# Double-width Strassen-Winograd block products for the gate and FF1 pairs, with FF1 pairs interleaved into the FF2 chunks

A Trainium2 kernel in Tile, reviewed for correctness before it was run.

## The reference

~~~python
import jax, jax.numpy as jnp
from jax import lax
import numpy as np
D_MODEL = 1024
BATCH = 1
SEQ = 512
DEPTH = 1
CHUNK = 64
SG_BLOCK = 128
A_WIDTH = 1024
A_GROUPS = 8
A_GROUP_DIM = A_WIDTH // A_GROUPS
B_WIDTH = 1024
B_GROUPS = 8
CONV_WIDTH = 3
D_FF = 4 * D_MODEL
N_BRANCHES = 2
EPS = 1e-6
IN_COLS = 2 * A_WIDTH + 3 * B_WIDTH + N_BRANCHES * D_MODEL
kernel_name = "hybrid_sgmlp_shortconv_gated_block"
def rmsnorm(x, g):
    xf = x.astype(jnp.float32)
    y = xf * lax.rsqrt(jnp.mean(xf * xf, axis=-1, keepdims=True) + EPS)
    return (y * g.astype(jnp.float32)).astype(x.dtype)
def chunk_mask():
    c = jnp.arange(SG_BLOCK) // CHUNK
    return c[None, :] <= c[:, None]
def spatial_gating(u, v, w_s, b_s):
    bsz, s, _ = v.shape
    vb = v.reshape(bsz, s // SG_BLOCK, SG_BLOCK, A_GROUPS, A_GROUP_DIM)
    w = jnp.where(chunk_mask()[None], w_s, jnp.zeros_like(w_s))
    mixed = jnp.einsum('gij,bnjgc->bnigc', w, vb) + b_s.T[None, None, :, :, None]
    return u * mixed.reshape(bsz, s, A_WIDTH)
def causal_dwconv(z, w):
    s = z.shape[1]
    zp = jnp.pad(z, ((0, 0), (CONV_WIDTH - 1, 0), (0, 0)))
    y = w[0] * zp[:, 0:s]
    for k in range(1, CONV_WIDTH):
        y = y + w[k] * zp[:, k:k + s]
    return y
def setup_inputs(seed: int = 0) -> dict:
    key = jax.random.key(seed)
    ks = jax.random.split(key, 16)
    f32 = jnp.float32
    nrm = lambda k, shape, scale: jax.random.normal(k, shape, f32) * scale
    return {
        "x": nrm(ks[0], (BATCH, SEQ, D_MODEL), 1.0),
        "norm_mix_g": 1.0 + nrm(ks[1], (DEPTH, D_MODEL), 0.1),
        "w_in": nrm(ks[2], (DEPTH, D_MODEL, IN_COLS), D_MODEL ** -0.5),
        "b_gate": nrm(ks[3], (DEPTH, N_BRANCHES * D_MODEL), 0.01),
        "norm_v_g": 1.0 + nrm(ks[4], (DEPTH, A_WIDTH), 0.1),
        "w_s": nrm(ks[5], (DEPTH, A_GROUPS, SG_BLOCK, SG_BLOCK), SG_BLOCK ** -0.5),
        "b_s": 1.0 + nrm(ks[6], (DEPTH, A_GROUPS, SG_BLOCK), 0.1),
        "conv_w": nrm(ks[7], (DEPTH, CONV_WIDTH, B_WIDTH), CONV_WIDTH ** -0.5),
        "w_proj_a": nrm(ks[8], (DEPTH, A_WIDTH, D_MODEL), A_WIDTH ** -0.5),
        "w_proj_b": nrm(ks[9], (DEPTH, B_WIDTH, D_MODEL), B_WIDTH ** -0.5),
        "w_out": nrm(ks[10], (DEPTH, D_MODEL, D_MODEL), D_MODEL ** -0.5),
        "norm_ff_g": 1.0 + nrm(ks[11], (DEPTH, D_MODEL), 0.1),
        "w_ff1": nrm(ks[12], (DEPTH, D_MODEL, D_FF), D_MODEL ** -0.5),
        "w_ff2": nrm(ks[13], (DEPTH, D_FF, D_MODEL), D_FF ** -0.5),
        "norm_final_g": 1.0 + nrm(ks[14], (D_MODEL,), 0.1),
    }
def reference(x, norm_mix_g, w_in, b_gate, norm_v_g, w_s, b_s, conv_w, w_proj_a, w_proj_b,
              w_out, norm_ff_g, w_ff1, w_ff2, norm_final_g):
    split_at = [A_WIDTH, 2 * A_WIDTH, 2 * A_WIDTH + B_WIDTH, 2 * A_WIDTH + 2 * B_WIDTH,
                2 * A_WIDTH + 3 * B_WIDTH, 2 * A_WIDTH + 3 * B_WIDTH + D_MODEL]
    for l in range(DEPTH):
        h = rmsnorm(x, norm_mix_g[l])
        proj = jnp.einsum('bsd,dc->bsc', h, w_in[l])
        u, v, bg, cg, xs, ga, gb = jnp.split(proj, split_at, axis=-1)
        ga = ga + b_gate[l, :D_MODEL]
        gb = gb + b_gate[l, D_MODEL:]
        u = jax.nn.gelu(u, approximate=False)
        v = rmsnorm(jax.nn.gelu(v, approximate=False), norm_v_g[l])
        a = spatial_gating(u, v, w_s[l], b_s[l])
        c = bg * causal_dwconv(cg * xs, conv_w[l])
        m = (jax.nn.sigmoid(ga) * jnp.einsum('bsc,cd->bsd', a, w_proj_a[l])
             + jax.nn.sigmoid(gb) * jnp.einsum('bsc,cd->bsd', c, w_proj_b[l]))
        x = x + jnp.einsum('bsd,de->bse', m, w_out[l])
        hf = rmsnorm(x, norm_ff_g[l])
        z = jax.nn.relu(jnp.einsum('bsd,df->bsf', hf, w_ff1[l]))
        x = x + jnp.einsum('bsf,fd->bsd', z * z, w_ff2[l])
    return rmsnorm(x, norm_final_g)
_drawn_inputs = setup_inputs
def setup_inputs(seed=0):
    import zlib
    import numpy as np
    out = dict(_drawn_inputs(seed))
    spreads = {}
    factors = {'b_gate': 23.823}
    for name, (base, spread) in spreads.items():
        noise = np.random.default_rng([zlib.crc32(name.encode()), seed]).standard_normal(out[name].shape)
        drawn = base * np.exp(spread * noise) if base else spread * noise
        out[name] = __import__('jax').numpy.asarray(drawn.astype(out[name].dtype))
    for name, factor in factors.items():
        out[name] = (out[name] * factor).astype(out[name].dtype)
    return out
~~~

## The kernel before

This version passed the check below.

~~~python
from contextlib import ExitStack
import concourse.bass as bass
import concourse.tile as tile
from concourse import mybir
from concourse.masks import make_identity
from concourse._compat import with_exitstack
F32 = mybir.dt.float32
F32R = mybir.dt.float32r
BF16 = mybir.dt.bfloat16
AF = mybir.ActivationFunctionType
ALU = mybir.AluOpType
P = 128
S = 512
D = 1024
KT = D // P
KS = KT // 2
NB = S // P
N2 = S // 2
HALF = 512
FT = 32
NCH = 4
CF = FT // NCH
NP1 = FT // 2
EPS = 1e-6
N_WARM = 10
N_SLOTS = 32
N_WBUF = 4
V_BGATE, V_GV, V_CONV, V_GFF, V_GFIN, V_GMIX, V_N = 0, 16, 24, 48, 56, 64, 72
@with_exitstack
def hybrid_block(ctx, tc, xT, vecs, w_v, w_main, w_pair, w_s, b_s, out_a, out_b):
    nc = tc.nc
    const = ctx.enter_context(tc.tile_pool(name="const", bufs=1))
    big = ctx.enter_context(tc.tile_pool(name="big", bufs=1))
    raws = ctx.enter_context(tc.tile_pool(name="raws", bufs=2))
    work = ctx.enter_context(tc.tile_pool(name="work", bufs=8))
    small = ctx.enter_context(tc.tile_pool(name="small", bufs=1))
    ps = ctx.enter_context(tc.tile_pool(name="ps", bufs=7, space=bass.MemoryType.PSUM))
    ps1 = ctx.enter_context(tc.tile_pool(name="ps1", bufs=1, space=bass.MemoryType.PSUM))
    vec = const.tile([P, V_N], F32, name="vec")
    nc.scalar.dma_start(vec, vecs)
    nc.scalar.preload_act_table(AF.Gelu)
    warm = const.tile([P, 1, P], BF16, name="warm")
    nc.vector.memset(warm, 0.0)
    ident = const.tile([P, P], F32, name="ident")
    make_identity(nc, ident)
    ones = const.tile([P, P], F32, name="ones")
    nc.gpsimd.memset(ones, 1.0)
    inv_d = const.tile([P, 1], F32, name="inv_d")
    nc.gpsimd.memset(inv_d, 1.0 / D)
    expo = const.tile([P, NB], F32, name="expo")
    nc.gpsimd.memset(expo, -0.5)
    wp = ps1.tile([P, S], F32, name="st")
    for _ in range(N_WARM):
        nc.tensor.matmul(wp, warm[:, 0, :], warm.broadcast_to([P, NB, P]), start=True, stop=True)
    free = list(range(N_SLOTS))
    class Slot:
        def __init__(self, name, dtype=F32, shape=(2, S)):
            self.i = free.pop(0)
            self.t = big.tile([P, *shape], dtype, tag=f"s{self.i}", bufs=1, name=name)
        def give(self):
            free.append(self.i)
    def give(*slots):
        for s in slots:
            s.give()
    def slots(n, name, dtype=F32):
        return [Slot(f"{name}{k}", dtype) for k in range(n)]
    def hi_lo(ss):
        return [s.t[:, 0, :] for s in ss], [s.t[:, 1, :] for s in ss]
    def halves(ss):
        return [s.t[:, e, :] for s in ss for e in range(2)]
    def temp(name, n=S):
        t = work.tile([P, S + 2], F32, tag="temp", name=name)
        return t[:, :n]
    def col(base, j):
        return vec[:, base + j : base + j + 1]
    def split_into(hi, lo, src, scale=None):
        if scale is None:
            nc.scalar.copy(hi, src)
            nc.vector.tensor_tensor(lo, src, hi.bitcast(F32), op=ALU.subtract)
        else:
            nc.scalar.activation(hi, src, AF.Copy, scale=scale)
            nc.vector.scalar_tensor_tensor(
                lo, src, scale, hi.bitcast(F32), op0=ALU.mult, op1=ALU.subtract
            )
    def bank():
        return ps.tile([P, S], F32, name="bank")
    steps = []
    raw_of = {}
    loads = []
    wfree = list(range(N_WBUF))
    a22_busy = [False]
    def load(n):
        if n >= len(loads) or n in raw_of:
            return
        kind, i = loads[n]
        r = raws.tile([P, 4, S], F32, name="raw")
        if kind == "u":
            nc.sync.dma_start(
                r.rearrange("p (u a) s -> p u (a s)", u=2), w_main[i : i + 2].rearrange("u p f -> p u f")
            )
        else:
            nc.sync.dma_start(r, w_pair[i])
        raw_of[n] = r
    def add_operand(src, n=2):
        o = {"ready": False, "n": n}
        def step():
            if n == 2:
                o["buf"] = wfree.pop(0)
                tag = f"w{o['buf']}"
            else:
                assert not a22_busy[0]
                a22_busy[0] = True
                tag = "w22"
            hi = big.tile([P, n, S], F32R, tag=tag + "h", bufs=1, name="whi")
            lo = big.tile([P, n, S], F32R, tag=tag + "l", bufs=1, name="wlo")
            split_into(hi, lo, src())
            o["hi"], o["lo"], o["ready"] = hi, lo, True
        steps.append((step, o))
        return o
    def add_step(fn):
        steps.append((fn, None))
    def release(o):
        if o["n"] == 2:
            wfree.append(o["buf"])
        else:
            a22_busy[0] = False
    def pump(n=1):
        while steps and n:
            step, o = steps[0]
            if o is not None and (not wfree if o["n"] == 2 else a22_busy[0]):
                return
            steps.pop(0)
            step()
            n -= 1
    def need(o):
        while not o["ready"]:
            steps.pop(0)[0]()
    units = []
    pairs = []
    def plan_units(n):
        for _ in range(n // 2):
            ld = len(loads)
            loads.append(("u", len(units)))
            for e in range(2):
                units.append(add_operand(lambda ld=ld, e=e: raw_of[ld][:, 2 * e : 2 * e + 2, :]))
            add_step(lambda ld=ld: load(ld + 2))
    sums_t = None
    def plan_pair():
        ld = len(loads)
        loads.append(("p", len(pairs)))
        def raw(a, b):
            return raw_of[ld][:, a:b, :]
        s31, s42 = sums_t[0].t, sums_t[1].t
        def add1():
            nc.vector.tensor_tensor(s31, raw(1, 3), raw(3, 4).broadcast_to([P, 2, S]), op=ALU.add)
        def add2():
            nc.vector.tensor_tensor(s42[:, 1, :], s31[:, 1, :], raw(1, 2)[:, 0, :], op=ALU.add)
            nc.vector.tensor_tensor(s42[:, 0, :], s42[:, 1, :], raw(0, 1)[:, 0, :], op=ALU.add)
        tl = {}
        tl["a1"] = add_operand(lambda: raw(0, 2))
        add_step(add1)
        tl["s31"] = add_operand(lambda: s31)
        add_step(add2)
        tl["s42"] = add_operand(lambda: s42)
        tl["a22"] = add_operand(lambda: raw(2, 3), n=1)
        add_step(lambda: load(ld + 2))
        pairs.append(tl)
    late = []
    def run_late():
        if late:
            late.pop(0)()
    def flush_late():
        while late:
            run_late()
    state = {"next": 0}
    def unit_matmuls(psum, act_hi, act_lo):
        o = units[state["next"]]
        state["next"] += 1
        for k in range(KT):
            if k == 0 or k == KT // 2:
                pump()
                need(o)
            unit_k(psum, o, k, act_hi, act_lo)
            if k == KT // 2 - 1:
                run_late()
        release(o)
        run_late()
    def unit_k(psum, o, k, act_hi, act_lo, cols=slice(0, S)):
        hi, lo = (o[h].rearrange("p a s -> p (a s)") for h in ("hi", "lo"))
        c = slice(k * P, (k + 1) * P)
        nc.tensor.matmul(psum, hi[:, c], act_hi[k][:, cols], start=k == 0, stop=False)
        nc.tensor.matmul(psum, hi[:, c], act_lo[k][:, cols], start=False, stop=False)
        nc.tensor.matmul(psum, lo[:, c], act_hi[k][:, cols], start=False, stop=k == KT - 1)
    LEFT = {"P1": ("a1", 1, "B11"), "P2": ("a1", 0, "B21"), "D": ("a22", 0, "T4"), "F": ("s42", 0, "B22"),
            "P6": ("s42", 1, "T2"), "E": ("s31", 1, "T1"), "P7": ("s31", 0, "T3")}
    def product(p, right, name, out, first):
        t, g, r = LEFT[name]
        o = pairs[p][t]
        pump()
        need(o)
        for sl in range(KS):
            c = slice(sl * P, (sl + 1) * P)
            w_hi, w_lo = o["hi"][:, g, c], o["lo"][:, g, c]
            x_hi, x_lo = right[r, sl, 0], right[r, sl, 1]
            nc.tensor.matmul(out, w_hi, x_hi, start=first and sl == 0, stop=False, skip_group_check=True)
            nc.tensor.matmul(out, w_hi, x_lo, start=False, stop=False, skip_group_check=True)
            nc.tensor.matmul(out, w_lo, x_hi, start=False, stop=sl == KS - 1, skip_group_check=True)
        if name in ("P2", "D", "F", "P7"):
            release(o)
    def block_pair(p, right, first, second):
        A, P2, E = (bank()[:, :N2] for _ in range(3))
        c1, c2 = temp("c1"), temp("c2")
        product(p, right, "P1", A, True)
        nc.scalar.copy(c1[:, :N2], A)
        product(p, right, "P2", P2, True)
        nc.vector.tensor_add(c1[:, :N2], P2, c1[:, :N2])
        run_late()
        product(p, right, "E", E, True)
        nc.scalar.copy(c2[:, N2:], E)
        product(p, right, "P6", A, False)
        nc.scalar.copy(c1[:, N2:], A)
        run_late()
        product(p, right, "F", E, False)
        nc.vector.tensor_add(c1[:, N2:], E, c1[:, N2:])
        first(c1)
        def p7():
            product(p, right, "P7", A, False)
            nc.scalar.copy(c2[:, :N2], A)
            nc.vector.tensor_add(c2[:, N2:], c2[:, :N2], c2[:, N2:])
        def dd():
            product(p, right, "D", A, False)
            second(A, c2)
        late.extend([p7, dd])
    def right_of(b11, b2, t1, t2):
        r = {}
        for sl in range(KS):
            for hl in range(2):
                r["B11", sl, hl] = b11(sl, hl)
                for ss, two in ((b2, ("B21", "B22")), (t1, ("T1", "T3")), (t2, ("T2", "T4"))):
                    for e in range(2):
                        r[two[e], sl, hl] = ss[sl].t[:, hl, e * N2 : (e + 1) * N2]
        return r
    def combos(t1, t2, xa, xb):
        B11, B12, B21, B22 = xa[:, :N2], xa[:, N2:], xb[:, :N2], xb[:, N2:]
        a, b = temp("T1T3"), temp("T2T4")
        nc.vector.tensor_sub(a[:, :N2], B11, B12)
        nc.vector.tensor_sub(a[:, N2:], B22, B12)
        nc.vector.scalar_tensor_tensor(b[:, :N2], a[:, :N2], -1.0, B22, op0=ALU.mult, op1=ALU.subtract)
        nc.vector.scalar_tensor_tensor(b[:, N2:], b[:, :N2], -1.0, B21, op0=ALU.mult, op1=ALU.subtract)
        split_into(t1.t[:, 0, :], t1.t[:, 1, :], a)
        split_into(t2.t[:, 0, :], t2.t[:, 1, :], b)
    def rstd_cols(sums):
        n = sums.shape[1]
        ms = small.tile([P, n], F32, name=f"ms{n}")
        nc.vector.tensor_scalar(ms, sums, 1.0, EPS, op0=ALU.mult, op1=ALU.add)
        r = small.tile([P, n], F32, name=f"r{n}")
        nc.gpsimd.tensor_tensor(r, ms, expo[:, :n], op=ALU.pow)
        return r
    def rstd_of(acc, lo=0, n=NB):
        st = ps1.tile([P, S], F32, name="st")
        for b in range(n):
            nc.tensor.matmul(
                st[:, b : b + 1], acc[:, lo + b * P : lo + (b + 1) * P], inv_d, start=True, stop=True
            )
        return rstd_cols(st[:, :n])
    def spread(r, n=NB):
        dg = small.tile([P, n, P], F32, name=f"dg{n}")
        pt = bank()
        for b in range(n):
            nc.vector.tensor_scalar(dg[:, b, :], ident, r[:, b : b + 1], None, op0=ALU.mult)
            nc.tensor.matmul(pt[:, b * P : (b + 1) * P], ones, dg[:, b, :], start=True, stop=True)
        return pt
    def sum_squares(acc, src, k, n=S):
        if k == 0:
            nc.scalar.activation(acc, src, AF.Square)
        else:
            sq = temp("sq", n)
            nc.scalar.activation(sq, src, AF.Square)
            nc.vector.tensor_add(acc, acc, sq)
    sums_t = slots(2, "wsum")
    plan_units(KT)
    for _ in range(KS):
        plan_pair()
        plan_units(2)
    for _ in range(KS):
        plan_pair()
        plan_pair()
        plan_units(2)
    for _ in range(KS):
        plan_pair()
        plan_units(2)
    plan_units(KT)
    n_win = len(pairs)
    for ck in range(NCH):
        for _ in range(CF // 2 + (ck == 0) - (ck == NCH - 1)):
            plan_pair()
        plan_units(KT)
    xin_s = slots(KS, "xin")
    xin = halves(xin_s)
    x_s = slots(KT, "x", F32R)
    xh, xl = hi_lo(x_s)
    acc = small.tile([P, S], F32, name="acc")
    vt_s = slots(NB, "vt")
    vt = [[s.t[:, h, :] for h in range(2)] for s in vt_s]
    vp_s, vraw_s = [], []
    ws_s = None
    vsum = small.tile([P, 2, NB], F32, name="vsum")
    vparts = {}
    V_AHEAD = 3
    V_RAW = 3
    def prep_v(i):
        if i >= 2 * KT:
            pump()
            return
        h, k = divmod(i, KT)
        if h == 0:
            nc.sync.dma_start(xin[k], xT[k])
        if i % 2 == 0:
            if len(vraw_s) >= V_RAW:
                vraw_s.pop(0).give()
            vraw_s.append(Slot(f"vraw{i}"))
        t = vraw_s[-1].t[:, i % 2, :]
        nc.sync.dma_start(t, w_v[h, k])
        if i == KT + 1 or i == KT + 4:
            load(0 if i == KT + 1 else 1)
        vp = Slot(f"vp{h}{k}", F32R)
        vh, vl = vp.t[:, 0, :], vp.t[:, 1, :]
        if h == 0:
            split_into(xh[k], xl[k], xin[k], scale=col(V_GMIX, k))
        split_into(vh, vl, t)
        if KS <= i < KS + KT:
            sum_squares(acc, xin[i - KS], i - KS)
        vparts[i] = vp
    def v_gelu(h, b):
        nc.scalar.activation(vt[b][h], vbanks[h][b], AF.Gelu, scale=r[:, b : b + 1])
    def v_sq(h, b):
        sq = temp("sq")
        nc.vector.scalar_tensor_tensor(
            sq, vt[b][h], 1.0, vt[b][h], op0=ALU.mult, op1=ALU.mult,
            accum_out=vsum[:, h, b : b + 1],
        )
    xc1, xc2 = [], []
    def x_combos(sl):
        xg = []
        for k in (sl, sl + KS):
            xg.append(temp("xg"))
            nc.scalar.activation(xg[-1], xin[k], AF.Copy, scale=col(V_GMIX, k))
        xc1.append(Slot(f"xc1{sl}", F32R))
        xc2.append(Slot(f"xc2{sl}", F32R))
        combos(xc1[-1], xc2[-1], *xg)
    r = None
    vbanks = [None, None]
    for i in range(V_AHEAD):
        prep_v(i)
    for i in range(2 * KT):
        h, k = divmod(i, KT)
        if k == 0:
            vbanks[h] = [bank() for _ in range(NB)]
        prep_v(i + V_AHEAD)
        if i == KT:
            r = rstd_of(acc)
            for b in range(NB):
                v_gelu(0, b)
        vp = vparts.pop(i)
        vh, vl = vp.t[:, 0, :], vp.t[:, 1, :]
        for ws, xs in ((vh, xh), (vl, xh), (vh, xl)):
            for b in range(NB):
                nc.tensor.matmul(
                    vbanks[h][b], xs[k][:, b * P : (b + 1) * P], ws,
                    start=k == 0 and ws is vh and xs is xh, stop=k == KT - 1 and xs is xl,
                )
        vp.give()
        if KT < i <= KT + NB:
            v_sq(0, i - KT - 1)
        if i == KT + 1:
            ws_s = [Slot("wsT", F32, (KT, P)), Slot("bsb", F32, (KT, P))]
            wsT, bsb = (s.t for s in ws_s)
            for e in range(0, KT, 4):
                nc.scalar.dma_start(wsT[:, e : e + 4, :], w_s[:, e : e + 4, :])
                nc.scalar.dma_start(bsb[:, e : e + 4, :], b_s[:, e : e + 4, :])
        if i == KT + 4:
            nc.vector.memset(wsT[64:128, :, 0:64], 0.0)
        if i in (KT + 4, KT + 6):
            x_combos(len(xc1))
    for b in range(NB):
        v_gelu(1, b)
        v_sq(1, b)
    give(*vraw_s)
    Rp = spread(r)
    R = small.tile([P, S], F32, name="R")
    nc.vector.tensor_copy(R, Rp)
    R2 = small.tile([P, S], F32, name="R2")
    nc.vector.tensor_mul(R2, R, R)
    vms = small.tile([P, NB], F32, name="vms")
    nc.vector.tensor_add(vms, vsum[:, 0, :], vsum[:, 1, :])
    nc.vector.tensor_scalar(vms, vms, 1.0 / D, None, op0=ALU.mult)
    rv = rstd_cols(vms)
    for b in range(NB):
        for h in range(2):
            nc.vector.tensor_scalar(vt[b][h], vt[b][h], rv[:, b : b + 1], None, op0=ALU.mult)
    a_s = []
    us = {}
    def u_unit(j):
        pu = bank()
        unit_matmuls(pu, xh, xl)
        t = temp("t_u")
        nc.vector.tensor_mul(t, pu, R)
        nc.scalar.activation(t, t, AF.Gelu)
        us[j] = t
    def mix(g):
        pm = bank()
        for b in range(NB):
            nc.tensor.matmul(
                pm[:, b * P : (b + 1) * P], vt[b][g // 4][:, (g % 4) * P : (g % 4 + 1) * P], wsT[:, g, :],
                start=True, stop=True,
            )
        t = temp("t_m")
        nc.vector.scalar_tensor_tensor(
            t.rearrange("p (b i) -> p b i", i=P), pm.rearrange("p (b i) -> p b i", i=P), col(V_GV, g),
            bsb[:, g : g + 1, :].broadcast_to([P, NB, P]), op0=ALU.mult, op1=ALU.add,
        )
        nc.vector.tensor_mul(t, t, us.pop(g))
        a_s.append(Slot(f"a{g}", F32R))
        split_into(a_s[g].t[:, 0, :], a_s[g].t[:, 1, :], t)
    LAG = 3
    for j in range(KT):
        u_unit(j)
        if j < 2:
            x_combos(len(xc1))
            if j == 1:
                give(*xin_s)
        if j >= LAG:
            mix(j - LAG)
    right_x = right_of(
        lambda sl, hl: x_s[sl].t[:, hl, :N2], x_s[KS:], xc1, xc2
    )
    def gate(p, n, j0, then):
        def first(c1):
            nc.vector.tensor_mul(c1, c1, R)
            nc.scalar.activation(c1, c1, AF.Sigmoid, bias=col(V_BGATE + 8 * n, j0))
            then(j0, c1)
        def second(n21, c2):
            nc.vector.tensor_mul(c2[:, :N2], n21, R[:, :N2])
            nc.vector.tensor_mul(c2[:, N2:], c2[:, N2:], R[:, N2:])
            nc.scalar.activation(c2, c2, AF.Sigmoid, bias=col(V_BGATE + 8 * n, j0 + 1), scale=-1.0)
            then(j0 + 1, c2)
        block_pair(p, right_x, first, second)
    pair_no = {"next": 0}
    def next_pair():
        pair_no["next"] += 1
        return pair_no["next"] - 1
    m1_s = []
    sgs = {}
    for p in range(KS):
        gate(next_pair(), 0, 2 * p, sgs.__setitem__)
        if p == 0:
            for g in range(KT - LAG, KT):
                mix(g)
            give(*vt_s, *ws_s)
            ah, al = hi_lo(a_s)
        m1_s.append(Slot(f"m1{p}"))
        pps = []
        for e in range(2):
            pps.append(bank())
            unit_matmuls(pps[e], ah, al)
        for e in range(2):
            nc.vector.tensor_mul(m1_s[p].t[:, e, :], pps[e], sgs.pop(2 * p + e))
    give(*a_s)
    m1 = halves(m1_s)
    c_s = slots(KT, "c", F32R)
    ch, cl = hi_lo(c_s)
    def c_pair(j0):
        tc_, ys = {}, {}
        def c_first(c1):
            nc.vector.tensor_mul(c1, c1, R2)
            tc_[0] = c1
        def c_second(n21, c2):
            nc.vector.tensor_mul(c2[:, :N2], n21, R2[:, :N2])
            nc.vector.tensor_mul(c2[:, N2:], c2[:, N2:], R2[:, N2:])
            tc_[1] = c2
        def conv(e, z):
            j = j0 + e
            y = temp("y")
            w = [col(V_CONV + 8 * i, j) for i in range(3)]
            nc.vector.tensor_scalar(y, z[:, 0:S], w[0], None, op0=ALU.mult)
            for i in (1, 2):
                nc.vector.scalar_tensor_tensor(y, z[:, i : S + i], w[i], y, op0=ALU.mult, op1=ALU.add)
            nc.vector.tensor_mul(y, y, R)
            ys[e] = y
        def x_first(c1):
            z = temp("z", S + 2)
            nc.vector.memset(z[:, 0:2], 0.0)
            nc.vector.tensor_mul(z[:, 2 : S + 2], tc_[0], c1)
            conv(0, z)
        def x_second(n21, c2):
            z = temp("z", S + 2)
            nc.vector.memset(z[:, 0:2], 0.0)
            nc.vector.tensor_mul(z[:, 2 : N2 + 2], n21, tc_[1][:, :N2])
            nc.vector.tensor_mul(z[:, N2 + 2 : S + 2], c2[:, N2:], tc_[1][:, N2:])
            conv(1, z)
        block_pair(next_pair(), right_x, c_first, c_second)
        block_pair(next_pair(), right_x, x_first, x_second)
        pbs = []
        for e in range(2):
            pbs.append(bank())
            unit_matmuls(pbs[e], xh, xl)
        for e in range(2):
            nc.vector.tensor_mul(ys[e], pbs[e], ys[e])
            split_into(ch[j0 + e], cl[j0 + e], ys[e])
    for p in range(KS):
        c_pair(2 * p)
    m_s = []
    done_m = [0]
    def split_m(upto):
        for j in range(done_m[0], upto):
            m_s.append(Slot(f"m{j}", F32R))
            split_into(m_s[j].t[:, 0, :], m_s[j].t[:, 1, :], m1[j])
        done_m[0] = upto
    for p in range(KS):
        gate(next_pair(), 1, 2 * p, sgs.__setitem__)
        last = p == KS - 1
        for e in range(2):
            j = 2 * p + e
            pp = bank()
            unit_matmuls(pp, ch, cl)
            if last and e == 0:
                give(*x_s, *xc1, *xc2)
                split_m(j)
            nc.vector.tensor_mul(sgs[j], pp, sgs[j])
            nc.vector.tensor_add(m1[j], m1[j], sgs.pop(j))
            if last:
                split_m(j + 1)
    give(*c_s, *m1_s)
    mh, ml = hi_lo(m_s)
    res_s = slots(KS, "res")
    res = halves(res_s)
    for k in (0, 4, 1, 5, 2, 6, 3, 7):
        nc.sync.dma_start(res[k], xT[k])
    fb11 = slots(KS // 2, "fb11", F32R)
    fb2 = slots(KS, "fb2", F32R)
    ft1 = slots(KS, "ft1", F32R)
    ft2 = slots(KS, "ft2", F32R)
    def f_b11(sl, hl):
        return fb11[sl // 2].t[:, hl, (sl % 2) * N2 : (sl % 2 + 1) * N2]
    right_f = right_of(f_b11, fb2, ft1, ft2)
    xg = {}
    for n in range(KT):
        j = n // 2 + KS * (n % 2)
        po = bank()
        unit_matmuls(po, mh, ml)
        nc.vector.tensor_add(res[j], po, res[j])
        xg[j] = temp("xg")
        nc.scalar.activation(xg[j], res[j], AF.Copy, scale=col(V_GFF, j))
        if n % 2:
            split_into(fb2[j - KS].t[:, 0, :], fb2[j - KS].t[:, 1, :], xg[j])
            combos(ft1[j - KS], ft2[j - KS], xg.pop(j - KS), xg.pop(j))
        else:
            split_into(f_b11(j, 0), f_b11(j, 1), xg[j][:, :N2])
        sum_squares(acc, res[j], n)
    give(*m_s)
    acc2 = None
    Rf = small.tile([P, S], F32, name="R")
    z_s = slots(CF + 2, "z", F32R)
    def z_tile(i):
        t = z_s[i % len(z_s)].t
        return t[:, 0, :], t[:, 1, :]
    def z_split(i, t):
        nc.scalar.activation(t, t, AF.Square)
        split_into(*z_tile(i), t)
    def z_first(i, c1):
        nc.vector.scalar_tensor_tensor(c1, c1, 0.0, Rf, op0=ALU.max, op1=ALU.mult)
        z_split(i, c1)
    def z_second(i, n21, c2):
        nc.vector.scalar_tensor_tensor(c2[:, :N2], n21, 0.0, Rf[:, :N2], op0=ALU.min, op1=ALU.mult)
        nc.vector.scalar_tensor_tensor(c2[:, N2:], c2[:, N2:], 0.0, Rf[:, N2:], op0=ALU.min, op1=ALU.mult)
        z_split(i, c2)
    def scale_g(j, cs):
        nc.vector.tensor_scalar(res[j][:, cs], res[j][:, cs], col(V_GFIN, j), None, op0=ALU.mult)
    def finish_first(r):
        pr = spread(r, n=2)
        for k in range(0, KT, 2):
            o = Slot("o").t[:, 0, :].rearrange("p (e n) -> p e n", e=2)
            for e in range(2):
                nc.vector.tensor_mul(o[:, e, :], res[k + e][:, :N2], pr[:, :N2])
            nc.sync.dma_start(out_a[k : k + 2].rearrange("k p s -> p k s"), o)
    def turn(n):
        cs = slice(N2 + n * P, N2 + (n + 1) * P)
        hs = []
        for h in range(2):
            pt = bank()
            for k in range(4):
                nc.tensor.transpose(pt[:, k * P : (k + 1) * P], res[4 * h + k][:, cs], ident)
            hs.append(pt)
        return hs
    def finish_second(r, hs):
        for n in range(2):
            for h in range(2):
                o = Slot("ob").t[:, 0, :]
                if h == 0:
                    nc.scalar.activation(o, hs[n][h], AF.Copy, scale=r[:, n : n + 1])
                else:
                    nc.vector.tensor_scalar(o, hs[n][h], r[:, n : n + 1], None, op0=ALU.mult)
                eng = nc.scalar if h == 0 else nc.sync
                eng.dma_start(out_b[n, :, h * HALF : (h + 1) * HALF], o)
    def last_tiles(js):
        us = units[state["next"] : state["next"] + len(js)]
        state["next"] += len(js)
        for o in us:
            need(o)
        todo = []
        for hf in range(2):
            cs = slice(hf * N2, (hf + 1) * N2)
            for j, o in zip(js, us):
                py = bank()
                for k in range(KT):
                    unit_k(py[:, :N2], o, k, zh, zl, cols=cs)
                    if todo and k % 4 == 3:
                        todo.pop(0)()
                nc.vector.tensor_add(res[j][:, cs], py[:, :N2], res[j][:, cs])
                if j != js[-1]:
                    sum_squares(acc2[hf], res[j][:, cs], j, n=N2)
                else:
                    sq = temp("sq", N2)
                    nc.scalar.activation(sq, res[j][:, cs], AF.Square)
                scale_g(j, cs)
            got = {}
            def sums(hf=hf, sq=sq, got=got):
                nc_acc = acc2[hf]
                st = ps1.tile([P, S], F32, name="st")
                for b in range(2):
                    bs = slice(b * P, (b + 1) * P)
                    nc.tensor.matmul(st[:, b : b + 1], nc_acc[:, bs], inv_d, start=True, stop=False)
                    nc.tensor.matmul(st[:, b : b + 1], sq[:, bs], inv_d, start=False, stop=True)
                got["r"] = rstd_cols(st[:, :2])
            if hf == 0:
                todo = [sums, lambda got=got: finish_first(got["r"])]
        sums()
        hs = [turn(n) for n in range(2)]
        finish_second(got["r"], hs)
    wait_rf, r2 = [], []
    def ff1_pair(p):
        def first(c1):
            if p == 0:
                wait_rf.append(lambda: z_first(0, c1))
            else:
                z_first(2 * p, c1)
        def second(n21, c2):
            z_second(2 * p + 1, n21, c2)
        block_pair(n_win + p, right_f, first, second)
        if p == 0:
            r2.append(rstd_of(acc))
            def p7_and_rf(p7=late.pop(0)):
                p7()
                nc.vector.tensor_copy(Rf, spread(r2[0]))
                wait_rf.pop()()
            late.insert(0, p7_and_rf)
    def side_by_side(zh, zl):
        pys, us = [], []
        for e in range(2):
            us.append(units[state["next"]])
            state["next"] += 1
            pump()
            need(us[e])
            pys.append(bank())
            for k in range(KT - 2):
                unit_k(pys[e], us[e], k, zh, zl)
                if k in (0, KT // 2):
                    run_late()
        for e in range(2):
            for k in (KT - 2, KT - 1):
                unit_k(pys[e], us[e], k, zh, zl)
            release(us[e])
        return dict(enumerate(pys))
    done = 0
    for ck in range(NCH):
        end = min((ck + 1) * CF // 2 + 1, NP1)
        for p in range(done, end):
            ff1_pair(p)
        done = end
        zh, zl = zip(*[z_tile(ck * CF + i) for i in range(CF)])
        last = ck == NCH - 1
        if last:
            acc2 = [acc[:, :256], acc[:, 256:]]
        pys = side_by_side(zh, zl) if last else {}
        for j in range(KT - 2 if last else KT):
            if j in pys:
                py = pys[j]
            else:
                py = bank()
                unit_matmuls(py, zh, zl)
            nc.vector.tensor_add(res[j], py, res[j])
            if last:
                for hf in range(2):
                    sum_squares(acc2[hf], res[j][:, hf * N2 : (hf + 1) * N2], j, n=N2)
                scale_g(j, slice(0, S))
        if last:
            give(*fb11, *fb2, *ft1, *ft2)
            last_tiles([KT - 2, KT - 1])
def kernel(x, norm_mix_g, w_in, b_gate, norm_v_g, w_s, b_s, conv_w, w_proj_a, w_proj_b,
           w_out, norm_ff_g, w_ff1, w_ff2, norm_final_g):
    import numpy as np
    import concourse.bacc as bacc
    from concourse.bass_utils import run_bass_kernel_spmd
    f = lambda a: np.asarray(a)
    x, w_in, b_gate, conv_w = f(x)[0], f(w_in)[0], f(b_gate)[0], f(conv_w)[0]
    def units(w, kg=None):
        K, M = w.shape
        g = w.reshape(K // D, KT, P, M // P, P).transpose(3, 0, 2, 1, 4)
        return g.reshape(M // P, K // D, P, D)
    A = 1024
    u_w, v_w, b_w, c_w, x_w, ga_w, gb_w = (w_in[:, i * A : (i + 1) * A] for i in range(7))
    def woven(*ws):
        return np.stack([units(w)[:, 0] for w in ws], 1).reshape(-1, P, D)
    def blocks(w):
        M = w.shape[1]
        g = w.reshape(2, KS, P, M // 256, 2, P)
        a = {(i, k): g[k - 1, :, :, :, i - 1].transpose(2, 1, 0, 3) for i in (1, 2) for k in (1, 2)}
        g = np.stack([a[1, 2], a[1, 1], a[2, 2], a[2, 1]], 2)
        return g.reshape(M // 256, P, 4, S)
    w_pair = np.concatenate(
        [blocks(ga_w), np.stack([blocks(c_w), blocks(x_w)], 1).reshape(-1, P, 4, S), blocks(gb_w),
         blocks(f(w_ff1)[0])], 0)
    seq = [woven(u_w), woven(f(w_proj_a)[0]), woven(b_w), woven(f(w_proj_b)[0])]
    seq.append(units(f(w_out)[0])[[n // 2 + KS * (n % 2) for n in range(KT)], 0])
    ff2 = units(f(w_ff2)[0])
    for ck in range(NCH):
        seq.append(ff2[:, ck])
    w_main = np.concatenate(seq, 0)
    w_v = np.ascontiguousarray(v_w.reshape(KT, P, 2, HALF).transpose(2, 0, 1, 3))
    def cols(v):
        return np.asarray(v).reshape(-1, P).T
    vecs = np.ascontiguousarray(np.concatenate(
        [cols(b_gate), cols(f(norm_v_g)[0]), cols(conv_w),
         cols(f(norm_ff_g)[0]), cols(f(norm_final_g)), cols(f(norm_mix_g)[0])], 1))
    arrays = {
        "xT": np.ascontiguousarray(x.T).reshape(KT, P, S),
        "vecs": vecs,
        "w_v": w_v,
        "w_main": w_main,
        "w_pair": w_pair,
        "w_sT": np.ascontiguousarray(f(w_s)[0].transpose(2, 0, 1)),
        "b_sb": np.ascontiguousarray(np.broadcast_to(f(b_s)[0][None], (P, 8, P))),
    }
    nc = bacc.Bacc("TRN2", target_bir_lowering=False, num_devices=1)
    t = {k: nc.dram_tensor(k, a.shape, mybir.dt.from_np(a.dtype), kind="ExternalInput").ap()
         for k, a in arrays.items()}
    oa = nc.dram_tensor("out_a", (KT, P, S // 2), F32, kind="ExternalOutput").ap()
    ob = nc.dram_tensor("out_b", (2, P, D), F32, kind="ExternalOutput").ap()
    with tile.TileContext(nc) as tc:
        hybrid_block(tc, t["xT"], t["vecs"], t["w_v"], t["w_main"], t["w_pair"], t["w_sT"], t["b_sb"], oa, ob)
    got = run_bass_kernel_spmd(nc, [arrays], core_ids=[0]).results[0]
    first = np.asarray(got["out_a"]).reshape(D, S // 2).T
    second = np.asarray(got["out_b"]).reshape(S // 2, D)
    return np.concatenate([first, second], 0)[None]
~~~

## The change

The gate and FF1 block products now stream the high and low halves of the right operand as one 512-column matmul against `w_hi`. The `w_lo` correction is still added over 256 columns, which cuts each slice from three matmuls to two. The two halves of the bank are kept apart through the Winograd sums and folded on VectorE in the new `wide_pair`, while the convolution pairs keep the narrow form. FF1 work is also split by `ff1_parts`, so that one pair of a chunk runs between the two halves of the FF2 units, with two more `z` slots to hold the extra lookahead.

~~~diff
--- before.py
+++ after.py
@@ -192,54 +192,96 @@
         nc.tensor.matmul(psum, hi[:, c], act_lo[k][:, cols], start=False, stop=False)
         nc.tensor.matmul(psum, lo[:, c], act_hi[k][:, cols], start=False, stop=k == KT - 1)
     LEFT = {"P1": ("a1", 1, "B11"), "P2": ("a1", 0, "B21"), "D": ("a22", 0, "T4"), "F": ("s42", 0, "B22"),
             "P6": ("s42", 1, "T2"), "E": ("s31", 1, "T1"), "P7": ("s31", 0, "T3")}
-    def product(p, right, name, out, first):
+    def product(p, right, name, out, first, wide=False):
+        half, two = out[:, :N2], out.rearrange("p (e n) -> p e n", e=2)
         t, g, r = LEFT[name]
         o = pairs[p][t]
         pump()
         need(o)
-        for sl in range(KS):
-            c = slice(sl * P, (sl + 1) * P)
-            w_hi, w_lo = o["hi"][:, g, c], o["lo"][:, g, c]
-            x_hi, x_lo = right[r, sl, 0], right[r, sl, 1]
-            nc.tensor.matmul(out, w_hi, x_hi, start=first and sl == 0, stop=False, skip_group_check=True)
-            nc.tensor.matmul(out, w_hi, x_lo, start=False, stop=False, skip_group_check=True)
-            nc.tensor.matmul(out, w_lo, x_hi, start=False, stop=sl == KS - 1, skip_group_check=True)
+        kw = dict(skip_group_check=True)
+        cs = [slice(sl * P, (sl + 1) * P) for sl in range(KS)]
+        w_hi, w_lo = ([o[h][:, g, c] for c in cs] for h in ("hi", "lo"))
+        x2 = [right[r, sl] for sl in range(KS)]
+        if wide:
+            for sl in range(KS):
+                nc.tensor.matmul(two, w_hi[sl], x2[sl], start=first and sl == 0, stop=False, **kw)
+            for sl in range(KS):
+                nc.tensor.matmul(half, w_lo[sl], x2[sl][:, 0, :], start=False, stop=sl == KS - 1, **kw)
+        else:
+            for sl in range(KS):
+                nc.tensor.matmul(half, w_hi[sl], x2[sl][:, 0, :], start=first and sl == 0, stop=False, **kw)
+                nc.tensor.matmul(half, w_hi[sl], x2[sl][:, 1, :], start=False, stop=False, **kw)
+                nc.tensor.matmul(half, w_lo[sl], x2[sl][:, 0, :], start=False, stop=sl == KS - 1, **kw)
         if name in ("P2", "D", "F", "P7"):
             release(o)
     def block_pair(p, right, first, second):
-        A, P2, E = (bank()[:, :N2] for _ in range(3))
+        A, P2, E = (bank() for _ in range(3))
+        A_, P2_, E_ = (b[:, :N2] for b in (A, P2, E))
         c1, c2 = temp("c1"), temp("c2")
         product(p, right, "P1", A, True)
-        nc.scalar.copy(c1[:, :N2], A)
+        nc.scalar.copy(c1[:, :N2], A_)
         product(p, right, "P2", P2, True)
-        nc.vector.tensor_add(c1[:, :N2], P2, c1[:, :N2])
+        nc.vector.tensor_add(c1[:, :N2], P2_, c1[:, :N2])
         run_late()
         product(p, right, "E", E, True)
-        nc.scalar.copy(c2[:, N2:], E)
+        nc.scalar.copy(c2[:, N2:], E_)
         product(p, right, "P6", A, False)
-        nc.scalar.copy(c1[:, N2:], A)
+        nc.scalar.copy(c1[:, N2:], A_)
         run_late()
         product(p, right, "F", E, False)
-        nc.vector.tensor_add(c1[:, N2:], E, c1[:, N2:])
+        nc.vector.tensor_add(c1[:, N2:], E_, c1[:, N2:])
         first(c1)
         def p7():
             product(p, right, "P7", A, False)
-            nc.scalar.copy(c2[:, :N2], A)
+            nc.scalar.copy(c2[:, :N2], A_)
             nc.vector.tensor_add(c2[:, N2:], c2[:, :N2], c2[:, N2:])
         def dd():
             product(p, right, "D", A, False)
-            second(A, c2)
+            second(A_, c2)
+        late.extend([p7, dd])
+    def wide_pair(p, right, first, second):
+        A, P2, E = (bank() for _ in range(3))
+        c1, c2 = temp("c1"), temp("c2")
+        t1, t2, t3 = temp("t1"), temp("t2"), temp("t3")
+        def fold(out, t):
+            nc.vector.tensor_add(out, t[:, :N2], t[:, N2:])
+        product(p, right, "P1", A, True, wide=True)
+        nc.scalar.copy(t1, A)
+        product(p, right, "P2", P2, True, wide=True)
+        nc.vector.tensor_add(t1, P2, t1)
+        fold(c1[:, :N2], t1)
+        run_late()
+        product(p, right, "E", E, True, wide=True)
+        nc.scalar.copy(t2, E)
+        product(p, right, "P6", A, False, wide=True)
+        nc.scalar.copy(t3, A)
+        run_late()
+        product(p, right, "F", E, False, wide=True)
+        nc.vector.tensor_add(t3, E, t3)
+        fold(c1[:, N2:], t3)
+        first(c1)
+        def p7():
+            product(p, right, "P7", A, False, wide=True)
+            t4 = temp("t4")
+            nc.scalar.copy(t4, A)
+            nc.vector.tensor_add(t2, t4, t2)
+            fold(c2[:, N2:], t2)
+        def dd():
+            product(p, right, "D", A, False, wide=True)
+            t5 = temp("t5", N2)
+            nc.scalar.copy(t5, A[:, N2:])
+            nc.vector.tensor_add(c2[:, :N2], A[:, :N2], t5)
+            second(c2)
         late.extend([p7, dd])
     def right_of(b11, b2, t1, t2):
         r = {}
         for sl in range(KS):
-            for hl in range(2):
-                r["B11", sl, hl] = b11(sl, hl)
-                for ss, two in ((b2, ("B21", "B22")), (t1, ("T1", "T3")), (t2, ("T2", "T4"))):
-                    for e in range(2):
-                        r[two[e], sl, hl] = ss[sl].t[:, hl, e * N2 : (e + 1) * N2]
+            r["B11", sl] = b11(sl)
+            for ss, two in ((b2, ("B21", "B22")), (t1, ("T1", "T3")), (t2, ("T2", "T4"))):
+                for e in range(2):
+                    r[two[e], sl] = ss[sl].t[:, :, e * N2 : (e + 1) * N2]
         return r
     def combos(t1, t2, xa, xb):
         B11, B12, B21, B22 = xa[:, :N2], xa[:, N2:], xb[:, :N2], xb[:, N2:]
         a, b = temp("T1T3"), temp("T2T4")
@@ -276,8 +318,13 @@
         else:
             sq = temp("sq", n)
             nc.scalar.activation(sq, src, AF.Square)
             nc.vector.tensor_add(acc, acc, sq)
+    def ff1_parts(ck):
+        h = CF // 2
+        ends = [min(ck * h + h + e, NP1) for e in (1, 2)]
+        begin = min(ck * h + 2, NP1) if ck else 0
+        return [range(begin, ends[0]), range(ends[0], ends[1])]
     sums_t = slots(2, "wsum")
     plan_units(KT)
     for _ in range(KS):
         plan_pair()
@@ -291,11 +338,12 @@
         plan_units(2)
     plan_units(KT)
     n_win = len(pairs)
     for ck in range(NCH):
-        for _ in range(CF // 2 + (ck == 0) - (ck == NCH - 1)):
-            plan_pair()
-        plan_units(KT)
+        for part in ff1_parts(ck):
+            for _ in part:
+                plan_pair()
+            plan_units(KT // 2)
     xin_s = slots(KS, "xin")
     xin = halves(xin_s)
     x_s = slots(KT, "x", F32R)
     xh, xl = hi_lo(x_s)
@@ -431,21 +479,20 @@
                 give(*xin_s)
         if j >= LAG:
             mix(j - LAG)
     right_x = right_of(
-        lambda sl, hl: x_s[sl].t[:, hl, :N2], x_s[KS:], xc1, xc2
+        lambda sl: x_s[sl].t[:, :, :N2], x_s[KS:], xc1, xc2
     )
     def gate(p, n, j0, then):
         def first(c1):
             nc.vector.tensor_mul(c1, c1, R)
             nc.scalar.activation(c1, c1, AF.Sigmoid, bias=col(V_BGATE + 8 * n, j0))
             then(j0, c1)
-        def second(n21, c2):
-            nc.vector.tensor_mul(c2[:, :N2], n21, R[:, :N2])
-            nc.vector.tensor_mul(c2[:, N2:], c2[:, N2:], R[:, N2:])
+        def second(c2):
+            nc.vector.tensor_mul(c2, c2, R)
             nc.scalar.activation(c2, c2, AF.Sigmoid, bias=col(V_BGATE + 8 * n, j0 + 1), scale=-1.0)
             then(j0 + 1, c2)
-        block_pair(p, right_x, first, second)
+        wide_pair(p, right_x, first, second)
     pair_no = {"next": 0}
     def next_pair():
         pair_no["next"] += 1
         return pair_no["next"] - 1
@@ -539,10 +586,10 @@
     fb11 = slots(KS // 2, "fb11", F32R)
     fb2 = slots(KS, "fb2", F32R)
     ft1 = slots(KS, "ft1", F32R)
     ft2 = slots(KS, "ft2", F32R)
-    def f_b11(sl, hl):
-        return fb11[sl // 2].t[:, hl, (sl % 2) * N2 : (sl % 2 + 1) * N2]
+    def f_b11(sl):
+        return fb11[sl // 2].t[:, :, (sl % 2) * N2 : (sl % 2 + 1) * N2]
     right_f = right_of(f_b11, fb2, ft1, ft2)
     xg = {}
     for n in range(KT):
         j = n // 2 + KS * (n % 2)
@@ -554,14 +601,14 @@
         if n % 2:
             split_into(fb2[j - KS].t[:, 0, :], fb2[j - KS].t[:, 1, :], xg[j])
             combos(ft1[j - KS], ft2[j - KS], xg.pop(j - KS), xg.pop(j))
         else:
-            split_into(f_b11(j, 0), f_b11(j, 1), xg[j][:, :N2])
+            split_into(f_b11(j)[:, 0, :], f_b11(j)[:, 1, :], xg[j][:, :N2])
         sum_squares(acc, res[j], n)
     give(*m_s)
     acc2 = None
     Rf = small.tile([P, S], F32, name="R")
-    z_s = slots(CF + 2, "z", F32R)
+    z_s = slots(CF + 4, "z", F32R)
     def z_tile(i):
         t = z_s[i % len(z_s)].t
         return t[:, 0, :], t[:, 1, :]
     def z_split(i, t):
@@ -569,11 +616,10 @@
         split_into(*z_tile(i), t)
     def z_first(i, c1):
         nc.vector.scalar_tensor_tensor(c1, c1, 0.0, Rf, op0=ALU.max, op1=ALU.mult)
         z_split(i, c1)
-    def z_second(i, n21, c2):
-        nc.vector.scalar_tensor_tensor(c2[:, :N2], n21, 0.0, Rf[:, :N2], op0=ALU.min, op1=ALU.mult)
-        nc.vector.scalar_tensor_tensor(c2[:, N2:], c2[:, N2:], 0.0, Rf[:, N2:], op0=ALU.min, op1=ALU.mult)
+    def z_second(i, c2):
+        nc.vector.scalar_tensor_tensor(c2, c2, 0.0, Rf, op0=ALU.min, op1=ALU.mult)
         z_split(i, c2)
     def scale_g(j, cs):
         nc.vector.tensor_scalar(res[j][:, cs], res[j][:, cs], col(V_GFIN, j), None, op0=ALU.mult)
     def finish_first(r):
@@ -643,11 +689,11 @@
             if p == 0:
                 wait_rf.append(lambda: z_first(0, c1))
             else:
                 z_first(2 * p, c1)
-        def second(n21, c2):
-            z_second(2 * p + 1, n21, c2)
-        block_pair(n_win + p, right_f, first, second)
+        def second(c2):
+            z_second(2 * p + 1, c2)
+        wide_pair(n_win + p, right_f, first, second)
         if p == 0:
             r2.append(rstd_of(acc))
             def p7_and_rf(p7=late.pop(0)):
                 p7()
@@ -670,20 +716,21 @@
             for k in (KT - 2, KT - 1):
                 unit_k(pys[e], us[e], k, zh, zl)
             release(us[e])
         return dict(enumerate(pys))
-    done = 0
     for ck in range(NCH):
-        end = min((ck + 1) * CF // 2 + 1, NP1)
-        for p in range(done, end):
+        parts = ff1_parts(ck)
+        for p in parts[0]:
             ff1_pair(p)
-        done = end
         zh, zl = zip(*[z_tile(ck * CF + i) for i in range(CF)])
         last = ck == NCH - 1
         if last:
             acc2 = [acc[:, :256], acc[:, 256:]]
         pys = side_by_side(zh, zl) if last else {}
         for j in range(KT - 2 if last else KT):
+            if j == KT // 2:
+                for p in parts[1]:
+                    ff1_pair(p)
             if j in pys:
                 py = pys[j]
             else:
                 py = bank()
~~~

## The check

The check is the build for the chip, then a run in the instruction-level simulator with its race detector on. The run must end, and the outputs must be finite and agree with the reference within bounds. The ways it can end:

A. it passes
B. a data race: two accesses to the same memory (SBUF, PSUM or DRAM) that nothing orders, a PSUM bank conflict among them
C. a semaphore race: a wait that different increments can meet, or an increment or clear that is not ordered with a wait and can change what the wait sees
D. deadlock or hang: instructions wait on each other for ever, whether the build finds the cycle, the simulator stops, or the run times out
E. NaN or inf turns up in an output or on the way
F. wrong values: finite, but they differ from the reference by more than the check allows
G. a read of memory that was never written or still holds another tile's data, or an access out of bounds
H. the build refuses the kernel: no space, an operand or instruction that the hardware rules do not allow, or a check of the builder such as low-precision accumulation
I. the chip stops the program with an error

## The review, before the run

**PSUM accumulation.** In `wide_pair`, P1 opens A with `start=first and sl == 0` over all 512 columns of `two`. The `w_lo` matmuls then add to `half` with `start=False`. The Trainium skill's PSUM page says a start clears the bits of the whole bank and that later matmuls add where bits are set. P6, P7 and D pass `first=False`, so they add over both halves. P2 and E open their own banks and F adds to E. Every column that `nc.scalar.copy(t1, A)` and its siblings read has been written.

**Stop flag on the upper half.** Columns 256..511 never see `stop=True`, because only the `half` matmul carries it. The same page says the stop flag has no effect on the chip, and these matmuls carry `skip_group_check=True`. A builder or simulator rule against reading an unclosed group is the one thing the code cannot exclude.

**Algebra.**
- `t1` = P1+P2 folds to `c1[:, :N2]`.
- `t3` = (P1+P6)+(E+F) folds to `c1[:, N2:]`.
- `t2` = E is copied before F lands, then gains P1+P6+P7 and folds to `c2[:, N2:]`.
- `dd` writes A's two halves, after D, summed into `c2[:, :N2]`.

These match the old sums. Both halves of `c2` are written before `second(c2)`, and the signs (`scale=-1.0`, `ALU.min`) are unchanged.

**Operand rules.** The moving operand `[P, 2, 256]` and the output `two` have equal shapes, 512 fp32 columns in one bank. Each VectorE add has at most one PSUM input; `t5` exists for that reason.

**Temps, 8 buffers.** At gate p=0, `us[5..7]` are live. Adding `c1`, `t2`, `t3` gives 6, and the following `mix` also reaches 6. In FF1 pair 1, the deferred `c1`, `t2`, the new `c1`, `t4` and `c2` give 5. `c2` takes its slot only at its first write in `p7`. No point reaches 8, so there is no slot deadlock.

**Banks, 7 buffers.** Banks were already full tiles, and each pair still uses three. With the late A, a `py` and the `spread` bank, the count stays below 7.

**Slots, 32.** When `z_s` is built, `wsum` 2, `res` 4, `fb11` 2, `fb2` 4, `ft1` 4 and `ft2` 4 make 20. `CF + 4` = 12 brings the total to exactly 32, and `free.pop(0)` does not underflow. The eight output slots come after `give(*fb11, *fb2, *ft1, *ft2)` returns 14. The FIFO list already cycled all 32 tags, so SBUF use does not grow.

**`z` ring, modulo 12.** `ff1_parts` gives pairs 0–4 | 5, 6–8 | 9, 10–12 | 13, 14–15 | none: 16 pairs, each once.
- Chunk 0 reads slots 0–7 while pairs 4 and 5 write 8–11.
- Chunk 1 reads 8–11 and 0–3 while pairs 8 and 9 write 4–7.
- Chunk 2 reads 4–11 while pairs 12 and 13 write 0–3.
- Chunk 3 reads 0–7.

No live tile is overwritten. Ten slots would not have been enough for this order.

**Late work.** Pair 5's `p7` and `dd` run inside unit j=4, so z11 exists before chunk 1. `p7_and_rf` still precedes `dd`, so `Rf` is written before `z_second`.

**Weight queue.** Planning and execution share `ff1_parts` with 4 units after each part, so steps are consumed in order. When `need` forces a step, few earlier buffers (such as a previous `s31`) are held against `N_WBUF = 4`. `a22` is released by D before the next one can be forced.

**Narrow pairs.** `block_pair` passes whole banks, and `product` slices `half` from them. `c_second` and `x_second` still receive `A_`. The `[r, sl]` keys and `f_b11(j)[:, 0, :]` agree with the new layout.

**Ordering.** There is no manual synchronisation; all accesses go through tracked tiles. The numerics change only in summation order.

The least trusted place is the read of A, P2 and E columns 256..511 with no closing stop; next is the slot total of exactly 32.

A 86, B 1, C 1, D 3, E 1, F 3, G 2, H 3, I 0
Forecast: A

## The result

The version passed the check. It also gave the right result on a Trainium2 chip.

## Why

The check passed, and a Trainium2 run gave the right result. No run with a part left out is shown. The explanation below comes from reading the code, and every broken variant named is not run.

**Both halves of the bank are opened and accumulated together.** P1 issues `nc.tensor.matmul(two, w_hi[sl], x2[sl], start=first and sl == 0, ...)` over 512 columns. Its start therefore clears the bank's bits, and the same matmul writes every column. Columns 0..255 collect `w_hi` times the high part plus the `w_lo` correction. Columns 256..511 collect `w_hi` times the low part. P6, P7 and D pass `False` for `first`, so they add to both halves. Without `wide=True` on P1, `nc.scalar.copy(t1, A)` would read 256 columns that P1 never wrote.

**The snapshots fall between the right products.** `nc.scalar.copy(t2, E)` comes before F adds to the same bank, so `t2` holds E alone. `nc.scalar.copy(t3, A)` comes after P6 and before P7. Tile orders each copy against the matmuls on either side by their order in the code. Moving the copy of E below F would put E+F into the 2,2 result: finite and wrong.

**The fold happens once per output.** `fold(c1[:, :N2], t1)`, `fold(c1[:, N2:], t3)` and `fold(c2[:, N2:], t2)` each add the two halves. `dd` does the same for A through `t5`. Going through `t5` also keeps that add to one PSUM input. The Trainium skill's PSUM page says a second PSUM input to a VectorE instruction reads as zeros with no error.

**The `z` ring is exactly long enough.** Pair 5 now comes between units 3 and 4 of chunk 0 and writes z10 and z11. Chunk 0's later units still read z0..z7. With `CF + 4` = 12 tiles, z10 and z11 use slots 10 and 11. With the old `CF + 2` = 10 they would fall on slots 0 and 1. Program order would then put z10 there before units 4 to 7 read the old value of slot 0, and z11, which pair 5's `dd` writes at the end of unit 4, before units 5 to 7 read that of slot 1. Tile would order that faithfully, so it would be wrong values rather than a race. The later chunks also stay disjoint: pair 9 writes 6 and 7 beside reads of 8–11 and 0–3, and pair 13 writes 2 and 3 beside reads of 4–11.

**The slot list is used up without underflow.** When `z_s` is made, 2 + 4 + 2 + 4 + 4 + 4 = 20 slots are held, and 12 more make 32. A thirteenth would fail in `free.pop(0)`. The output slots come only after `give(*fb11, *fb2, *ft1, *ft2)` returns 14.

**Planning and execution agree.** Both loops call `ff1_parts(ck)`, and the planner emits `plan_units(KT // 2)` after each part. That matches `if j == KT // 2:` at run time. If the planner had kept `plan_units(KT)` after all pairs, the weight steps would have stood in another order than their use.

**Scratch space does not grow.** `t1` to `t5` all come from `temp`, which uses the one tag `temp` with 8 buffers.

The evidence does not show how much slack remained in temps, banks or weight buffers. Nor does it show the size of the numerical error or whether the kernel became faster. Columns 256..511 are read without a matmul carrying `stop=True` over them. The pass shows that this was accepted here, but not which check `skip_group_check=True` turns off.

## On a chip

The Trainium skill's PSUM page says that a mistake with the written-bits on the chip gives wrong numbers and no error, and that the bits persist from the previous kernel. Here the full-bank starts on P1, P2 and E make those bits irrelevant for their banks by the code, and the Trainium2 run gave the right result. Nothing shown covers other inputs or repeated runs.

## The review in hindsight

The forecast was right. Three counts decided it. The first was the full-width start on P1, "Every column that `nc.scalar.copy(t1, A)` and its siblings read has been written". The second was the `z` ring, worked out chunk by chunk modulo 12 against the pair numbers. The third was the slot total of 32. The remark that ten slots would not have been enough ties the change in `z_s` to the new position of pair 5.

Some steps were thinner than the rest. "few earlier buffers (such as a previous `s31`) are held against `N_WBUF = 4`" was not counted over the steps. The bank line, "the count stays below 7", lists holders without giving a total. Both conclusions are consistent with the pass.

The place named as least trusted, reading columns with no closing stop, turned out harmless. The review already had what speaks for it: the stop flag has no effect on the chip, and the matmuls carry `skip_group_check=True`. Whether the builder or simulator has a rule that this flag turned off is not shown.

## What to carry to other kernels

When a matmul is widened so that one bank holds two partial results, check that a single start opens the bank, that every column later read is written from that start on, and that each result folds both halves exactly once. When a producer is moved in between the consumers of earlier tiles, recount a ring that the code indexes itself, as `z_tile` does: the tiles still to be read plus the tiles written ahead must fit, because Tile keeps the code's order for conflicting accesses to a tile and an overlap would show as wrong values. Derive the planned order and the executed order from one function, as `ff1_parts` does here, so that a prefetch queue is less likely to drift from its use. The unit split is still written twice here, as `plan_units(KT // 2)` and as `if j == KT // 2:`, so compare those as well.
